# A change to a kernel

A Trainium2 kernel in raw Bass. Each change is traced through the code before it is run; then its result is given, and at the end why.

## The inputs

From the reference program:

~~~python
D_MODEL = 1024
BATCH = 1
SEQ = 256
DEPTH = 2
HEAD_DIM = 64
ATTN_SCALE = HEAD_DIM ** -0.5
SWA_HEADS = D_MODEL // 128
SWA_KV_HEADS = SWA_HEADS // 4
SWA_GROUP = SWA_HEADS // SWA_KV_HEADS
SWA_WINDOW = 128
SWA_BLOCK = 128
SC_WIDTH = D_MODEL // 2
SC_KSIZE = 3
MOBA_HEADS = D_MODEL // 128
MOBA_BLOCK = 256
MOBA_TOPK = 3
MOBA_QCHUNK = 32
N_ALIBI_HEADS = SWA_HEADS + MOBA_HEADS
FFN_HIDDEN = -(-8 * D_MODEL // (3 * 256)) * 256
ALPHA = (2 * DEPTH) ** 0.25
BETA = (8 * DEPTH) ** -0.25
LN_EPS = 1e-5
A_Q = SWA_HEADS * HEAD_DIM
A_KV = SWA_KV_HEADS * HEAD_DIM
C_QKV = MOBA_HEADS * HEAD_DIM
PROJ_SIZES = (A_Q, A_KV, A_KV,
              SC_WIDTH, SC_WIDTH, SC_WIDTH,
              C_QKV, C_QKV, C_QKV,
              D_MODEL, D_MODEL, D_MODEL)
PROJ_SPLITS = tuple(int(s) for s in np.cumsum(PROJ_SIZES)[:-1])
PROJ_WIDTH = int(sum(PROJ_SIZES))
CTX_LEN = 256
GRID_W = 64
EPS = 1e-6
HALF = 0.5
D_FF = 2816
N_ADA = 9
CONV_CH = 384
CONV_K = 31
N_HEADS = 8
def setup_inputs(seed=0):
    out = dict(first_inputs(seed))
    for name, value in second_inputs(seed + 1).items():
        if name != "x":
            out[name + "_2"] = value
    return out
def setup_inputs(seed=0):
    import zlib
    import numpy as np
    out = dict(_drawn_inputs(seed))
    spreads = {}
    factors = {'attn_sinks': 8.0,
     'ctx_2': 4.66,
     'g_ffn1_2': 8.0,
     'g_mix_2': 8.0,
     'b_dw_2': 32.433,
     'ln_g_conv_2': 46.503,
     'ln_b_conv_2': 51.507,
     'b_pw_conv_2': 32.049,
     'g_qnorm_2': 8.0,
     'w_uq_2': 2.749,
     'g_kvnorm_2': 8.0,
     'b_fourier_2': 31.445,
     'b_bgate_2': 24.105,
     'g_ffn2_2': 8.0,
     'g_final_2': 7.764}
    for name, (base, spread) in spreads.items():
        noise = np.random.default_rng([zlib.crc32(name.encode()), seed]).standard_normal(out[name].shape)
        drawn = base * np.exp(spread * noise) if base else spread * noise
        out[name] = jnp.asarray(drawn.astype(out[name].dtype))
    for name, factor in factors.items():
        out[name] = (out[name] * factor).astype(out[name].dtype)
    return out
~~~

## The kernel

This version passes the check below. Parts that the changes do not touch are left out, as marked.

~~~python
from contextlib import ExitStack
import numpy as np
import concourse.bass as bass
from concourse import mybir
ALU = mybir.AluOpType
ACT = mybir.ActivationFunctionType
F32 = mybir.dt.float32
F32R = mybir.dt.float32r
AX_X = mybir.AxisListType.X
P = 128
L = 2
D = 1024
DT = D // P
S = 256
QT = S // P
HD = 64
H = 8
FF = 2816
FT = FF // P
CHUNKS = [8, 8, FT - 16]
CHUNKS2 = [8, FT - 16, 8]
EARLY = 12
ALPHA = (2 * L) ** 0.25
BESIDE_UNITS = 36
GROUP = 4
GROUP_AT = [0, 7, 14, 21]
CONV_AT = {12: 0, 13: 1, 19: 2, 20: 3, 26: 4, 28: 5}
CONV_HIGH_AT = 27
APPLY_AT = {1: [1, 3, 5, 7], 2: [1, 4, 7, 10]}
TRI = 3 * P
LN_AT = [23, 9]
LN_EPS = 1e-5
EPS = 1e-6
SLOTS = 4
AHEAD = 3
SLOT = 8 * P
NADA = 9
CT = 3
TAPS = 31
PAD = TAPS // 2
ROPE = 32
QK = HD + ROPE
QLT, KVT = 3, 2
FG = 4
SLOPES = [2.0 ** (-8.0 * (i + 1.0) / (2 * H)) for i in range(2 * H)]
ADA_TILES = L * NADA * DT
# ... lines 47 to 52 stand in the diff
       [(j, LATENT) for j in range(9, 16)]]
LATENTS_IN = [EARLY + 5, 10]
class Follow:
    def __init__(self, sum_, root, inverse, spread, tiles):
        self.sum, self.root, self.inverse, self.spread, self.tiles = sum_, root, inverse, spread, tiles
DOWN = Follow(1, 2, 1, 2, {2: [0], 3: [1, 2], 4: [3], 5: [4, 5], 6: [6], 7: [7]})
UP = Follow(3, 3, 3, 4, {4: [0], 5: [1], 6: [2], 7: [3], 8: [4], 9: [5], 10: [6], 11: [7]})
INTO = Follow(3, 3, 3, 4, {4: [0], 5: [1], 6: [2], 7: [3], 8: [4], 9: [5], 10: [6], 11: [7]})
INTO_LAST = Follow(2, 2, 2, 3, {3: [0], 4: [1, 2], 5: [3, 4], 6: [5, 6], 7: [7]})
AT_CHANGE = {j: [j] for j in range(DT)}
def stages():
    out = []
    def swiglu(up, down, chunks):
        for c, n in enumerate(chunks):
            out.append((f"{up}{c}", [8] * (2 * n)))
            out.append((f"{down}{c}", [n] * 8))
    for l in range(L):
        out.append((f"qkv{l}", [8] * 18))
        out.append((f"bbb{l}", [8] * 12))
        out.append((f"gate{l}", [8] * 24))
        out.append((f"merge{l}", [4] * 24))
        out.append((f"out{l}", [8] * 8))
        swiglu(f"up{l}", f"down{l}", CHUNKS)
    for l in range(L):
        swiglu(f"fup1{l}", f"fdown1{l}", CHUNKS2)
        out.append((f"mix{l}", [8] * 16))
        out.append((f"kv{l}", [KVT] * 8))
        out.append((f"q{l}", [QLT] * H))
        out.append((f"four{l}", [8, 4] * DT))
        out.append((f"bm{l}", [8, 4, 8, CT] * DT))
        out.append((f"bout{l}", [8] * 8))
        swiglu(f"fup2{l}", f"fdown2{l}", CHUNKS2)
    return out
def passes():
    order = []
    for name, units in stages():
        every = [(name, j) for j in range(len(units))]
        if name in ("fup200", "fup110"):
            order += [(name + "c", every[:EARLY]), (name + "l", every[:EARLY]), (name, every[EARLY:])]
        elif name in ("fdown102", "bout0", "fdown202"):
            order += [(name + "c", every), (name, every)]
        elif name == "fdown112":
            order += [(name, every), (name + "c", every)]
        elif name[:3] == "mix":
            order.append((name, [every[j] for j, _ in MIX[int(name[3])]]))
        elif name == "fup100":
            order.append((name + "c", every))
            up = every
        elif name == "fdown100":
            order += [(name + "c", every), ("fup100", up), (name, every)]
        else:
            order.append((name, every))
    return order
class Plan:
    def __init__(self):
        self.start, self.count, self.kt, self.offset = {}, {}, [], []
        size, place, at = {}, {}, 0
        for name, units in stages():
            for j, kt in enumerate(units):
                size[name, j], place[name, j] = kt, at
                at += P * kt * P
        for name, units in passes():
            self.start[name], self.count[name] = len(self.kt), len(units)
            for unit in units:
                self.kt.append(size[unit])
                self.offset.append(place[unit])
        self.units = len(self.kt)
        self.ada, at, loads = {}, 0, [0] * 4
        self.ada_end = []
        for name, n in BESIDE.items():
            iters = self.count[name] // SLOTS
# ... lines 124 to 131 stand in the diff
    def freed(self, u):
        return u // SLOTS
class Tally:
    def __init__(self, eng, sem):
        self.eng, self.sem, self.n, self.per, self.it = eng, sem, 0, 0, 0
    def add(self, ins, k=1):
        ins.then_inc(self.sem, k)
        self.n += k
        return ins
    def wait(self, k=0):
        self.n += k
        self.eng.wait_ge(self.sem, self.n + self.per * self.it)
    def enter(self, it, per):
        self.it, self.per, self.at = it, per, self.n
    def leave(self, iters):
        assert self.n - self.at == self.per, (self.sem, self.n - self.at, self.per)
        self.n += self.per * (iters - 1)
        self.it = self.per = 0
class Heads:
    def __init__(self, l):
        self.streams = (0, 1) if l < L - 1 else (1,)
        self.per = QT * len(self.streams)
        self.steps = H * self.per
        self.places = {}
        for m in range(DT):
            first = self.per * (m + 1)
            self.places[2 * m] = first
            self.places[2 * m + 1] = min(first + self.per // 2, self.steps)
        self.first = 2 if l < L - 1 else 4
        self.queries = {j: (j - self.first) // 2 for j in range(self.first, H)}
    def at(self, n):
        return n // self.per, self.streams[n % self.per // QT], n % QT
    def units_at(self, n):
        return [k for k, at in self.places.items() if at == n]
    def queries_at(self, n):
        return [j for j, at in self.queries.items() if at == n]
    def closes(self, n):
        return n and n % (2 * self.per) == 0
def repeat(eng, iters, body, tallies):
    if iters <= 0:
        return
    if iters == 1:
        body(0)
        return
    with eng.Fori(0, iters) as i:
        for t, per in tallies:
            t.enter(i, per)
        body(i)
        for t, _ in tallies:
            t.leave(iters)
# ... lines 182 to 197 left out
def program(nc, xT, ctxT, w_stream, w_ada, c_d, par1_d, par2_d, cst0_d, cst1_d, cst2_d, dft_d, out):
    plan = Plan()
    U = plan.start
    T2 = 2 * S
    with ExitStack() as ctx:
        def sem(name):
            return ctx.enter_context(nc.semaphore(name))
        def sb(where, name, shape, dt=F32):
            return where.enter_context(nc.sbuf_tensor(name, shape, dt))
# ... lines 207 to 214 left out
        cs = sb(ctx, "cs", [P, 2, D])
# ... lines 216 to 228 left out
        big2 = sb(two, "big2", [P, DT, T2])
# ... lines 230 to 263 left out
        def over(name, before, shape, dt):
            with ExitStack() as place:
                sb(place, name + "_ahead", [P, before * T2])
                return sb(place, name, shape, dt)
# ... lines 268 to 295 left out
        def in_group(i, first, n=GROUP):
# ... lines 297 to 303 left out
        s_ada_land = [sem(f"ada_landed{s}") for s in range(4)]
        s_ada_sum = sem("ada_sums_ready")
# ... lines 306 to 354 left out
        ring = lambda name: ring2 if name[0] == "f" else ring1
        block = ctx.enter_context(nc.Block())
        def after(u):
            return s_free[u % SLOTS], plan.freed(u) + 1
        def after_at(u0, j, i, per):
            u = u0 + j
            return s_free[u % SLOTS], plan.freed(u) + 1 + per // SLOTS * i
        @block.sync
        def _(sp):
            def load(u, it=0, per=0):
                if u >= SLOTS:
                    sp.wait_ge(s_low, u - SLOTS + 1 + per * it)
                n = plan.kt[u] * P
                if per:
                    src = w_stream[bass.ds((plan.offset[u + per] - plan.offset[u]) * it + plan.offset[u], P * n)]
                else:
                    src = w_stream[plan.offset[u]:plan.offset[u] + P * n]
                sp.dma_start(raw[:, u % SLOTS, 0:n], src.rearrange("(p n) -> p n", p=P)).then_inc(s_land[u % SLOTS], 16)
            def run(u0, n, per):
                iters = n // per
                steps = {plan.offset[u + per] - plan.offset[u] for u in range(u0, u0 + n - per)}
                if len(steps) > 1:
                    iters = 1
                if iters > 1:
                    with sp.Fori(0, iters - 1) as i:
                        for j in range(per):
                            load(u0 + j, i, per)
                for u in range(u0 + max(iters - 1, 0) * per, u0 + n):
                    load(u)
            xin = xT.rearrange("p (t s) -> p t s", t=DT)
            load(0)
            for m in range(0, DT, 2):
                sp.dma_start(x1[:, m:m + 2, :], xin[:, m:m + 2, :]).then_inc(s_x[m // 2], 16)
                if m == 2:
                    load(1)
            for u in range(2, SLOTS):
                load(u)
            for name, n in plan.count.items():
# ... lines 393 to 405 left out
                    sp.wait_ge(s_used, U[name] + 1)
                    sp.dma_start(dft[:, 0:NDFT], dft_d).then_inc(s_dft, 16)
            for m in range(DT):
                sp.wait_ge(s_outv, m + 1)
                sp.dma_start(out[:, m * S:(m + 1) * S], big1[:, m, S:T2]).then_inc(s_out, 16)
            sp.wait_ge(s_out, 16 * DT)
        @block.gpsimd
        def _(pool):
            free = {"up00": ("merge0", 23), "up10": ("merge1", 23), "fup200": ("bout0c", 0)}
            rotations = {"fup102": 0, "fup112": 1}
            seams = {"fup102": (0, 1), "fup200": (0, 1), "fup202": (0, 1), "fup112": (1, 0)}
            added, squared = Tally(pool, s_add), Tally(pool, s_hsq)
            def add_squares(s):
                cols = slice(s * S, (s + 1) * S)
                for m in range(DT):
                    if m > 1:
                        added.wait()
                    squared.wait(1)
                    if m:
                        ins = nc.gpsimd.tensor_tensor(big1[:, 0, cols], big1[:, 0, cols], big1[:, m, cols], ALU.add)
                        if m < DT - 1:
                            added.add(ins)
                        else:
                            ins.then_inc(s_hsum, 1)
            def add_squares1():
                squared.wait(2)
                added.add(nc.gpsimd.tensor_tensor(lg[:, 0:2, :], lg[:, 0:2, :], lg[:, 2:4, :], ALU.add))
                for m in (1, 4, 5, 6):
                    if m > 1:
                        squared.wait(1)
                    added.wait()
                    ins = nc.gpsimd.tensor_tensor(lg[:, 0, :], lg[:, 0, :], lg[:, m, :], ALU.add)
                    if m < 6:
                        added.add(ins)
                    else:
                        ins.then_inc(s_hsum, 1)
            pool.wait_ge(s_used, SLOTS)
            pool.dma_start(cs[:, :, :], c_d.rearrange("p (s d) -> p s d", s=2)).then_inc(s_c, 16)
            for name, (first, per, _, _) in plan.ada.items():
                if name in free:
                    stage, j = free[name]
                    pool.wait_ge(*after(U[stage] + j))
                if name == "fup100":
                    pool.wait_ge(s_mid, DT)
                def load(r, i):
                    n = P * D
                    at = (first + r) * n
                    src = w_ada[at:at + n] if i is None else w_ada[bass.ds(per * n * i + at, n)]
# ... lines 454 to 466 stand in the diff
                            load(r, i)
                if name == "up02":
                    add_squares1()
                for s in seams.get(name, ()):
                    add_squares(s)
                if name in rotations:
                    l = rotations[name]
                    pool.wait_ge(s_used, U[f"kv{l}"] + 1)
                    pool.dma_start(big2[HD:QK, :, :], vt[HD:QK, 3, :].unsqueeze(1).to_broadcast([ROPE, H, T2])
                                   ).then_inc(s_kcopy, 16)
        @block.scalar
        def _(act):
            val, stat, turned, head, applied = (Tally(act, s) for s in (s_val, s_stat, s_turned, s_head, s_applied))
            sc = nc.scalar
            def high(u, it=0, per=0):
                if u >= plan.units:
                    return
                act.wait_ge(s_land[u % SLOTS], 16 * (u // SLOTS + 1) + 16 * (per // SLOTS) * it)
                if u >= SLOTS:
                    act.wait_ge(s_used, u - SLOTS + 1 + per * it)
                n = plan.kt[u] * P
                sc.copy(whi[:, u % SLOTS, 0:n], raw[:, u % SLOTS, 0:n]).then_inc(s_high, 1)
            def stream(u0, n, per, evac, tallies=(), then=None, ahead=False):
                iters = n // per
                if then is not None:
                    for j in range(n):
                        if ahead:
                            high(u0 + j + AHEAD)
                        evac(j % per, j // per)
                        if not ahead:
                            high(u0 + j + AHEAD)
                        then(j)
                    return
                def body(i):
                    for j in range(per):
                        if ahead:
                            high(u0 + j + AHEAD, i, per)
                        evac(j, i)
                        if not ahead:
                            high(u0 + j + AHEAD, i, per)
                repeat(act, iters - 1, body, tallies)
                for j in range(per):
                    if ahead:
                        high(u0 + n - per + j + AHEAD)
                    evac(j, iters - 1)
                    if not ahead:
                        high(u0 + n - per + j + AHEAD)
            def done(u0, j, i, per):
# ... lines 515 to 559 left out
            def hidden(name, c0, c1, sg, hid, ht, then=None, tile=0):
# ... lines 561 to 570 left out
                stream(u0, plan.count[name], 4, evac, then=then, ahead=True)
# ... lines 572 to 574 left out
            def root1():
                stat.wait(1)
                sc.activation(tok[:, 1, 0:QT], aux[:, 0:QT, 0], ACT.Sqrt, bias=ln_eps, scale=1.0 / D).then_inc(s_aval, 1)
# ... lines 578 to 589 left out
            def norm1(name, g, b):
# ... lines 591 to 594 left out
                for t in range(QT):
                    ins = sc.activation(tok[:, 1, t:t + 1], aux[:, t:t + 1, 0], ACT.Sqrt, bias=tok[:, 0, QT + t:QT + t + 1],
                                        scale=1.0 / D)
# ... lines 598 to 607 left out
            def half_square(s, m, u0=None):
                if u0 is not None:
# ... lines 610 to 612 left out
                ins.then_inc(s_nsq if u0 is None else s_hsq, 1)
            def half_root(s, at):
                stat.wait(1)
                sc.activation(tok[:, 1, QT * s:QT * s + QT], aux[:, at:at + QT, 0], ACT.Sqrt, bias=rms_eps,
                              scale=1.0 / D).then_inc(s_aval, 1)
# ... lines 618 to 647 left out
            for l in range(L):
# ... lines 649 to 651 left out
                for j in range(18):
# ... lines 653 to 657 left out
                    elif j >= 14:
# ... lines 659 to 669 left out
                for i in range(BESIDE_UNITS):
                    high(u1 + i + AHEAD)
                    done(u1, i, 0, 0)
                    to = bbb[:, i, :] if i < 12 else gates[(i - 12) // DT][:, (i - 12) % DT, :]
                    sc.copy(to, pair(u1, i)[:, 0:S]).then_inc(read(u1, i), 1)
# ... lines 675 to 696 left out
                for c, n in enumerate(CHUNKS):
# ... lines 698 to 707 left out
                    elif l == L - 1 and c == 1:
                        stream(U[f"down{l}{c}"], 8, 4, lambda j, i: None, then=beside_shift(1))
                    elif l < L - 1 and c == len(CHUNKS) - 1:
# ... lines 711 to 721 left out
            def norm2(l, which, c0, ready):
# ... lines 723 to 725 left out
                sc.activation(tok[:, 1, c0 // P:4], aux[:, c0 // P:4, 0], ACT.Sqrt, bias=rms_eps,
                              scale=1.0 / D).then_inc(s_aval, 1)
                if which is None:
# ... lines 729 to 738 left out
            def follow(l, which, s, f, before, silu=False):
                def then(j):
# ... lines 741 to 748 left out
                    for m in f.tiles.get(j, ()):
# ... lines 750 to 760 left out
            def ffn2(l, f, which, before):
# ... lines 762 to 767 left out
                elif before:
# ... lines 769 to 774 left out
                hidden2(up + "1", 0 if before is not None else S, T2)
                stream(U[down + "1"], 8, 4, lambda j, i: None)
                hidden2(up + "2", 0 if before is not None else S, T2)
# ... lines 778 to 842 left out
            for l in range(L):
# ... lines 844 to 853 left out
                for at, (j, (ca, cb)) in enumerate(MIX[l]):
# ... lines 855 to 862 left out
                    elif 9 <= j < 12:
                        sc.activation(acc[:, j - 9, ca:cb], src, ACT.Sigmoid).then_inc(read(u0, at), 1)
                    else:
                        to = (big1[:, j, ca:cb] if j < 2 else vt[:, j - 3, ca:cb] if j < 6 else
                              big2[:, 4 + j - 6, ca:cb] if j < 9 else big2[:, j - 12, ca:cb])
                        sc.copy(to, src).then_inc(read(u0, at), 1)
# ... lines 869 to 944 left out
        def _(dve):
# ... lines 946 to 948 left out
            def low(u, it=0, per=0):
                if u >= plan.units:
                    return
                dve.wait_ge(s_high, u + 1 + per * it)
                n = plan.kt[u] * P
                ve.tensor_tensor(wlo[:, u % SLOTS, 0:n], raw[:, u % SLOTS, 0:n],
                                 whi[:, u % SLOTS, 0:n].bitcast(F32), ALU.subtract).then_inc(s_low, 1)
            def stream(u0, n, per, evac, tallies=(), then=None, ahead=False, late=lambda j, i: None):
                iters = n // per
                if then is not None:
                    for j in range(n):
                        evac(j % per, j // per)
                        low(u0 + j + AHEAD)
                        late(j % per, j // per)
                        then(j)
                    return
                def body(i):
                    for j in range(per):
                        if ahead:
                            low(u0 + j + AHEAD, i, per)
                        evac(j, i)
                        if not ahead:
                            low(u0 + j + AHEAD, i, per)
                        late(j, i)
                repeat(dve, iters - 1, body, tallies)
                for j in range(per):
                    if ahead:
                        low(u0 + n - per + j + AHEAD)
                    evac(j, iters - 1)
                    if not ahead:
                        low(u0 + n - per + j + AHEAD)
                    late(j, iters - 1)
            def done(u0, j, i, per):
                dve.wait_ge(s_used, u0 + j + per * i + 1)
            def bank(u0, j):
                return banks[(u0 + j) % SLOTS]
            def read(u0, j):
                return s_free[(u0 + j) % SLOTS]
            def rest(dst, src, hi):
                ve.tensor_tensor(dst, src, hi.bitcast(F32), ALU.subtract).then_inc(s_split, 1)
            def chained(ins):
                step.add(ins)
                step.wait()
            nothing = lambda j, i: None
            norms, nhi = Tally(dve, s_first), Tally(dve, s_nhi)
            low(0)
            for m in range(DT):
                ahi.wait(1)
                rest(x1lo[:, m, :], x1[:, m, :], x1hi[:, m, :])
                if m == 3:
                    low(1)
            for u in range(2, AHEAD):
                low(u)
            def ada(name, j, i):
                first, per, loads, before = plan.ada[name]
                for o in range(2 * per):
# ... lines 1005 to 1011 stand in the diff
                    if not (isinstance(i, int) and first + o + i == 0):
                        dve.wait_ge(s_ada_sum, 2 * per * i + (2 * first + o))
                    out_ = waste2 if name[0] == "f" else waste1
                    ve.tensor_tensor_reduce(out_, ring(name)[r],
                                            cs[:, s, :].rearrange("p (a b) -> p a b", a=out_.shape[1]), 1.0, 0.0,
                                            ALU.mult, ALU.add, sums[:, o:o + 1]).then_inc(s_ada_sum, 1)
                if j == 3:
                    dve.wait_ge(s_ada_sum, 2 * per * i + 2 * (first + per))
                    ve.tensor_tensor(
                        mod[:, :, :, :].rearrange("p l t s -> p (l t) s")[:, bass.ds(per * i + first, per), :],
                        sums[:, 0:2 * per].rearrange("p (t s) -> p t s", s=2),
                        par2[:, bass.ds(per * i + (first + PAR2["b_ada"][0]), per)].unsqueeze(2)
                        .to_broadcast([P, per, 2]), ALU.add).then_inc(s_ada_mod, 1)
            def logits1(l, g, k):
                kind, sm = kind_of(g)
                hh = GROUP * (g % 2) + k
                score.wait(1)
                if g >= 2:
                    dve.wait_ge(s_turned, 2 * H * l + GROUP * (g - 2) + k + 1)
                slope = SLOPES[hh if kind == "a" else H + hh]
                cols = logit_cols(g, k)
                chained(ve.scalar_tensor_tensor(logits[:, cols], dist[kind], -slope * HD ** 0.5,
                                                banks[4 + hh % 2][:, 0:TRI], ALU.mult, ALU.add))
                ve.tensor_reduce(peak[:, GROUP * g + k, :], logits[:, cols].rearrange("p (b c) -> p b c", b=3), AX_X,
                                 ALU.max).then_inc(s_sread, 1)
            def biases1(l, g):
                kind, sm = kind_of(g)
                dve.wait_ge(s_sread, 2 * H * l + GROUP * (g + 1))
                r = slice(QT * GROUP * (g % 2), QT * GROUP * (g % 2 + 1))
                top = sm[:, 0, r].rearrange("p (h q) -> p h q", q=QT)
                pk = peak[:, GROUP * g:GROUP * (g + 1), :]
                if kind == "a":
                    sinks = p1("sinks", l, H * QT)[:, r]
                    step.add(ve.tensor_scalar(small[:, 3, r], sinks, HD ** 0.5, None, ALU.mult))
                step.add(ve.tensor_scalar(top[:, :, 0], pk[:, :, 0], 1.0, None, ALU.mult))
                chained(ve.tensor_tensor(top[:, :, 1], pk[:, :, 1], pk[:, :, 2], ALU.max))
                if kind == "a":
                    chained(ve.tensor_tensor(small[:, 0, r], small[:, 0, r], small[:, 3, r], ALU.max))
                    chained(ve.tensor_scalar(small[:, 1, r], small[:, 0, r], -HD ** -0.5, None, ALU.mult))
                    ve.tensor_tensor(small[:, 4, r], sinks, small[:, 1, r], ALU.add).then_inc(s_val, 1)
                else:
                    ve.tensor_scalar(smallc[:, 1, r], smallc[:, 0, r], -HD ** -0.5, None, ALU.mult).then_inc(s_val, 1)
            def scale1(g, k):
                kind, sm = kind_of(g)
                if k == 0:
                    r = slice(QT * GROUP * (g % 2), QT * GROUP * (g % 2 + 1))
                    aval.wait(QT * GROUP)
                    if kind == "a":
# ... lines 1060 to 1072 left out
            def attend1(l, i):
                for g, k in in_group(i, 9):
                    scale1(g, k)
                for g, k in in_group(i, 0):
                    logits1(l, g, k)
                for g, _ in in_group(i, 4, 1):
                    biases1(l, g)
                for first, half in ((13, 0), (15, 1)):
                    for g, _ in in_group(i, first, 1):
                        low1(g, half)
                if i in CONV_AT:
                    short_conv(l, CONV_AT[i])
            def short_conv(l, part):
                if part == 0:
                    dve.wait_ge(*after(U[f"bbb{l}"] + 11))
                    step.add(ve.tensor_tensor(bbb[:, 0:4, :], bbb[:, 0:4, :], bbb[:, 8:12, :], ALU.mult))
                elif part < 4:
                    w = p1("conv_w", l, 12)
                    step.wait()
                    k, d = 3 - part, part - 1
                    for j in range(4):
                        wk = w[:, 4 * k + j:4 * k + j + 1]
                        if d == 0:
                            ins = ve.tensor_scalar(bbb[:, 8 + j, :], bbb[:, j, :], wk, None, ALU.mult)
                        else:
                            ins = ve.scalar_tensor_tensor(bbb[:, 8 + j, d:S], bbb[:, j, 0:S - d], wk,
                                                          bbb[:, 8 + j, d:S], ALU.mult, ALU.add)
                        step.add(ins)
                elif part == 4:
                    step.wait()
                    ve.tensor_tensor(bbb[:, 8:12, :], bbb[:, 8:12, :], bbb[:, 4:8, :], ALU.mult).then_inc(s_val, 1)
                else:
                    ahi.wait(1)
                    rest(y1lo[:, 4:8, :], bbb[:, 8:12, :], y1hi[:, 4:8, :])
            def hidden(name, c0, c1, sg, hid, hi, lo, then=None, tile=0):
                u0 = U[name]
                def evac(j, i):
                    k = j // 2
                    if j % 2:
                        dve.wait_ge(*after_at(u0, j - 1, i, 4))
                        done(u0, j, i, 4)
                        ve.tensor_tensor(hid(k)[:, c0:c1], sg(k)[:, c0:c1], bank(u0, j)[:, c0:c1],
                                         ALU.mult).then_inc(read(u0, j), 1)
                def late(j, i):
                    k = j // 2
                    if j % 2:
                        ahi.wait(1)
                        t = 2 * i + (tile + k)
# ... lines 1121 to 1126 stand in the diff
                                 value.unsqueeze(2).to_broadcast([P, n, P]), ALU.mult).then_inc(s_dop, 1)
            def centre1():
                mean.wait(1)
                for m in range(0, DT, 2):
                    ve.scalar_tensor_tensor(x1[:, m:m + 2, :], banks[6][:, 0:S].unsqueeze(1).to_broadcast([P, 2, S]),
                                            -1.0 / D, x1[:, m:m + 2, :], ALU.mult, ALU.add).then_inc(s_val, 1)
            def variance1(m):
                if m == 0:
                    nsq.wait(1)
                    return
                nsq.wait(1)
                chained(ve.tensor_tensor(lg[:, 0:2, :], lg[:, 0:2, :], lg[:, m:m + 2, :], ALU.add))
                if m == DT - 2:
                    ve.tensor_tensor(lg[:, 0, :], lg[:, 0, :], lg[:, 1, :], ALU.add).then_inc(s_dop, 1)
            def inverse1():
                aval.wait(1)
                chained(ve.reciprocal(tok[:, 1, 0:QT], tok[:, 1, 0:QT]))
                diagonal(rs1, tok[:, 1, 0:QT], QT)
            def scaled1():
                mean.wait(1)
                for m in range(0, DT, 2):
                    ve.tensor_tensor(lg[:, m:m + 2, :], x1[:, m:m + 2, :],
                                     banks[7][:, 0:S].unsqueeze(1).to_broadcast([P, 2, S]), ALU.mult).then_inc(s_val, 1)
            def centre(m, n, by):
                wide = banks[6][:, 0:S].unsqueeze(1).to_broadcast([P, n, S])
                return ve.scalar_tensor_tensor(x1[:, m:m + n, :], wide, by, x1[:, m:m + n, :], ALU.mult, ALU.add)
            def norm1(name, first):
                u0 = U[name]
                half = -1.0 / (D // 2)
                def evac(r, i):
                    j = 4 * i + r
                    done(u0, j, 0, 0)
                    if j > 4:
                        step.wait()
                    if first:
                        ins = ve.scalar_tensor_tensor(x1[:, j, :], x1[:, j, :], ALPHA, bank(u0, j)[:, 0:S],
                                                      ALU.mult, ALU.add)
                    else:
                        ins = ve.tensor_tensor(x1[:, j, :], x1[:, j, :], bank(u0, j)[:, 0:S], ALU.add)
                    ins.then_inc(read(u0, j), 1)
                    if j in (1, 2, 3, 5, 6):
                        dve.wait_ge(*after(u0 + j))
                        if j in (2, 3, 6):
                            step.wait()
                        ins = ve.tensor_tensor(xsum, x1[:, j - 1, :] if j in (1, 5) else xsum, x1[:, j, :], ALU.add)
                        if j in (3, 6):
                            ins.then_inc(s_dop, 1)
                        else:
# ... lines 1175 to 1193 left out
                chained(ve.tensor_scalar(a, banks[7][:, 0:QT], 1.0 / D, None, ALU.mult))
# ... lines 1195 to 1198 left out
                for m in range(0, DT, 2):
                    chained(centre(m, 2, -1.0 / D))
# ... lines 1201 to 1233 left out
            def half_weight(l, which):
                w = 3 * which
                dve.wait_ge(s_ada_mod, plan.ada_iterations(DT * (NADA * l + w + 2)))
# ... lines 1237 to 1263 left out
            def half_tiles(l, which, s, at, rms):
                made = []
                def then(j):
                    tiles = at.get(j, ())
# ... lines 1268 to 1364 left out
            def norm2(l, which, c0):
                add_square(DT - 1, c0)
                if which is not None:
                    half_weight(l, which)
                aval.wait(1)
                t0 = c0 // P
                chained(ve.reciprocal(tok[:, 1, t0:4], tok[:, 1, t0:4]))
                diagonal(rs2[:, c0:T2], tok[:, 1, t0:4], 4 - t0)
                mean.wait(1)
                rms = banks[4][:, c0:T2]
                if which is None:
                    for m in range(DT):
                        ve.scalar_tensor_tensor(big1[:, m, c0:T2], h[:, m, c0:T2], p2("g_final", 0, DT)[:, m:m + 1],
                                                rms, ALU.mult, ALU.mult).then_inc(s_outv, 1)
                    return
                halves = [(s, slice(s * S, (s + 1) * S)) for s in range(c0 // S, 2)]
                for m in range(DT + 2):
                    if m < DT:
                        for s, cols in halves:
                            ins = ve.scalar_tensor_tensor(big1[:, m, cols], h[:, m, cols], scl[:, which, m, s:s + 1],
                                                          banks[4][:, cols], ALU.mult, ALU.mult)
                        ins.then_inc(s_val, 1)
                    if m >= 2:
                        ahi.wait(1)
                        for s, cols in halves:
                            ins = ve.scalar_tensor_tensor(ulo[:, m - 2, cols], big1[:, m - 2, cols],
                                                          mods(l, 3 * which)[:, m - 2, s:s + 1],
                                                          uhi[:, m - 2, cols].bitcast(F32), ALU.add, ALU.subtract)
                        ins.then_inc(s_split, 1)
            def add_square(m, c0):
                if m:
                    dve.wait_ge(s_dve, step.n)
                nsq.wait(1)
                if m:
                    ins = ve.tensor_tensor(big1[:, 0, c0:T2], big1[:, 0, c0:T2], big1[:, m, c0:T2], ALU.add)
                    if m < DT - 1:
                        step.add(ins)
                    else:
                        ins.then_inc(s_dop, 1)
            def update(name, c0, end, gate, c1=None, then=None):
                u0 = U[name]
                def evac(j, i):
                    done(u0, j, i, 4)
                    m = 4 * i + j
                    for s in range(c0 // S, end // S):
                        cols = slice(s * S, (s + 1) * S)
                        ins = ve.scalar_tensor_tensor(h[:, m, cols], bank(u0, j)[:, cols], gate(m, s), h[:, m, cols],
                                                      ALU.mult, ALU.add)
                    ins.then_inc(read(u0, j), 1)
                    if c1 is not None and m:
# ... lines 1415 to 1420 stand in the diff
            def gate_of(f):
                return lambda m, s: hgt[:, int(f) - 1, :, :].rearrange("p t s -> p (t s)")[:, bass.ds(2 * m + s, 1)]
            def mix_gate(l):
                return lambda m, s: mod[:, l, :, :].rearrange("p t s -> p (t s)")[:, bass.ds(2 * (5 * DT + m) + s, 1)]
            def half_gate(l, f):
                part = {"1": 2, "2": 8}[f]
                dve.wait_ge(s_ada_mod, plan.ada_iterations(DT * (NADA * l + part + 1)))
                chained(ve.tensor_scalar(hgt[:, int(f) - 1, :, :], mods(l, part), 0.5, None, ALU.mult))
            def seam(one_, other, s, gate, l, which):
                def columns_of(s):
                    return s * S, (s + 1) * S
                update(one_, *columns_of(s), gate, then=lambda j: None)
                half_weight(l, which)
                first = follow(l, which, s, DOWN)
                def then(j):
                    first(j)
                update(other, *columns_of(1 - s), gate, then=then)
            def ffn2(l, f, which, split):
                up, down = f"fup{f}{l}", f"fdown{f}{l}"
                if l == 0 and f == "1":
                    hidden2("fup100c", 0, S, to_second)
                    half_gate(l, f)
                    update("fdown100c", 0, S, gate_of(f), then=half_tiles(0, 0, 1, AT_CHANGE, banks[4]))
                    hidden2("fup100", S, T2)
                    update("fdown100", S, T2, gate_of(f))
                elif split:
                    hidden2(up + "0c", 0, S, follow(l, which, 1, UP))
                    hidden2(up + "0l", S, T2)
                    hidden2(up + "0", 0, T2, tile=EARLY // 2)
                    half_gate(l, f)
                    update(down + "0", 0, T2, gate_of(f))
                else:
                    hidden2(up + "0", S, T2)
                    half_gate(l, f)
                    update(down + "0", S, T2, gate_of(f))
                hidden2(up + "1", 0 if split else S, T2)
                update(down + "1", 0 if split else S, T2, gate_of(f))
                hidden2(up + "2", 0 if split else S, T2)
            class Convolution:
                def __init__(self, l, c0):
                    self.l, self.c0, self.at, self.last = l, c0, 0, [0] * CT
                def taps(self, n):
                    w, b = p2("w_dw", self.l, TAPS * CT), p2("b_dw", self.l, CT)
                    for _ in range(min(n, TAPS * CT - self.at)):
                        k, m = self.at // CT, self.at % CT
                        a = acc[:, m, self.c0:T2].rearrange("p (s t) -> p s t", t=S)
                        v = vpad[:, m, self.c0 // S:2, k:k + S]
                        wk = w[:, k * CT + m:k * CT + m + 1]
# ... lines 1469 to 1658 left out
        def _(pe):
# ... lines 1660 to 1662 left out
            def two_units(u, hi, lo, c0, c1, late=8, from_=split):
                n = plan.kt[u]
                def start(v):
                    pe.wait_ge(s_low, v + 1)
                    if plan.freed(v):
                        pe.wait_ge(s_free[v % SLOTS], plan.freed(v))
# ... lines 1669 to 1686 left out
            def two_units_normed(u, hi, lo, c0, c1):
                start = (lambda v: (pe.wait_ge(s_low, v + 1),
                                    plan.freed(v) and pe.wait_ge(s_free[v % SLOTS], plan.freed(v))))
                n = plan.kt[u]
# ... lines 1691 to 1728 left out
            def unit(u0, j, i, per, hi, lo, c0, c1, paired=False, fresh=False):
# ... lines 1730 to 1733 left out
                elif plan.freed(u):
                    pe.wait_ge(s_free[u % SLOTS], plan.freed(u) + per // SLOTS * i)
                for a in range(c0, c1, S):
                    cols = slice(a, a + S)
                    out_ = banks[u % (2 if paired else SLOTS)][:, cols]
                    for k in range(plan.kt[u]):
# ... lines 1740 to 1744 left out
                        ins = te.matmul(out_, wlo[:, u % SLOTS, w], hi(k)[:, cols], start=False,
                                        stop=k == plan.kt[u] - 1)
                ins.then_inc(s_used, 1)
            def units_v(u, n, hi, lo, tt):
                for v in range(u, u + n):
                    pe.wait_ge(s_low, v + 1)
                    pe.wait_ge(s_free[v % SLOTS], plan.freed(v))
                s = slice(u % SLOTS, u % SLOTS + n)
                assert s.stop <= SLOTS
                for t in range(tt):
# ... lines 1755 to 1757 left out
                    for k in range(plan.kt[u]):
# ... lines 1759 to 1761 left out
                        ins = te.matmul(out_, hi(k)[:, rows_], wlo[:, s, w], start=False,
                                        stop=k == plan.kt[u] - 1)
                ins.then_inc(s_used, n)
            def stream(u0, n, per, hi, lo, c0, c1, ready=False, late=8, from_=split, normed=False):
                iters = n // per
# ... lines 1767 to 1778 left out
                repeat(pe, iters - first, body, [])
# ... lines 1780 to 1819 left out
            def each(name, hi, lo, c0, c1, then, from_=None, late=8):
                u0, first = U[name], 0
                if from_ is not None:
# ... lines 1823 to 1826 left out
                for j in range(first, plan.count[name]):
# ... lines 1828 to 1848 left out
            for l in range(L):
# ... lines 1850 to 1855 left out
                for j in range(2, 18):
                    if j == 5:
                        units_v(u0 + j, 1, hi_, lo_, QT)
                    elif j >= 14:
# ... lines 1860 to 1904 left out
            def ffn2(l, f, split_):
# ... lines 1906 to 1915 left out
                elif split_:
# ... lines 1917 to 1992 left out
            for l in range(L):
# ... lines 1994 to 2017 left out
                u0, units = U[f"mix{l}"], plan.count[f"mix{l}"]
# ... lines 2019 to 2044 left out
                for j in range(8):
                    if j < 4:
                        unit(u0, j, 0, 0, kvh, kvl, 0, T2)
                    elif j % 2 == 0:
# ... lines 2049 to 2077 left out
def tiles(w, cols=P):
    k, n = w.shape
    return np.ascontiguousarray(w.reshape(k // P, P, n // cols, cols).transpose(2, 1, 0, 3)).reshape(n // cols, -1)
def by_feature(v):
    return np.moveaxis(v.reshape(v.shape[:-1] + (v.shape[-1] // P, P)), -1, 0).reshape(P, -1)
SWAP = np.arange(ROPE) ^ (ROPE // 4)
def weight_stream(a):
    out = []
    for l in range(L):
        w = a["w_in"][l]
        q = w[:, 0:512].reshape(D, 2, 4, HD).transpose(0, 2, 1, 3).reshape(D, 512)
# ... lines 2089 to 2144 left out
def layouts(a):
    def tokens(x):
        return np.ascontiguousarray(x.reshape(S, DT, P).transpose(2, 1, 0)).reshape(P, -1)
    c = np.broadcast_to(np.concatenate([a["c_ctx_2"].reshape(-1), a["c_2"].reshape(-1)]), (P, 2 * D))
# ... lines 2149 to 2155 left out
    return {"xT": tokens(a["x"]), "ctxT": tokens(a["ctx_2"]), "w_stream": weight_stream(a),
            "w_ada": a["w_ada_2"].transpose(0, 2, 1).reshape(-1), "c": c, "par1": par1,
            "par2": par2, "cst0": c0, "cst1": c1, "cst2": c2, "dft": dft}
def kernel(**inputs):
# ... lines 2160 to 2165 left out
    args = [nc.dram_tensor(f"in_{n}", v.shape, _mybir.dt.from_np(v.dtype), kind="ExternalInput").ap()
# ... lines 2167 to 2171 left out
    return _np.ascontiguousarray(got.reshape(P, DT, S).transpose(2, 1, 0)).reshape(1, S, D)
~~~

## The check

Each version is built for the chip and then run in the instruction-level simulator with its race detector on. The run must end, and the outputs must be finite and agree with the reference within bounds. A version can fail by a data race, a semaphore race, a deadlock, NaN or inf, wrong values, a read of memory that it has not written, or a refusal by the build. The simulator fills memory that was never written with NaN and refuses most reads of bytes that still belong to an earlier tile.

## Change 1, to the kernel above

~~~diff
--- before.py
+++ after.py
@@ -47,6 +47,7 @@
 BESIDE = {"up00": 1, "up01": 2, "up02": 2, "up10": 1, "up11": 1, "up12": 1, "fup100": 1, "fdown100": 1, "fup101": 4,
           "fdown101": 3, "fup102": 4, "fup200": 3, "fdown200": 4, "fup201": 4, "fup202": 4, "fup110": 4, "fdown110": 4,
           "fup111": 4, "fup112": 3}
+ALTERNATE = 2
 CTX, LATENT, BOTH = (0, S), (S, 2 * S), (0, 2 * S)
 MIX = [[(j, CTX) for j in range(EARLY)] + [(j, LATENT) for j in range(EARLY)] + [(j, BOTH) for j in range(EARLY, 16)],
        [(j, LATENT) for j in (0, 1, 3, 4, 5, 6, 7, 8)] + [(0, CTX), (1, CTX), (2, BOTH)] +
@@ -124,8 +125,8 @@
             self.ada[name] = (at, n, tuple(loads), len(self.ada_end))
             self.ada_end += [at + n * (i + 1) for i in range(iters)]
             at += n * iters
-            for s in range(n):
-                loads[s] += iters
+            for s in range(ALTERNATE if n == 1 else n):
+                loads[s] += iters // ALTERNATE if n == 1 else iters
         assert at == ADA_TILES
     def ada_iterations(self, tiles):
         return sum(e < tiles for e in self.ada_end) + 1
@@ -454,13 +455,25 @@
                     to = ring(name)[r]
                     pool.dma_start(to, src.rearrange("(p a b) -> p a b", p=P,
                                                      a=to.shape[1])).then_inc(s_ada_land[r], 16)
+                def load_single(i):
+                    n, r = P * D, i % ALTERNATE
+                    to = ring(name)[r]
+                    pool.dma_start(to, w_ada[(first + i) * n:(first + i + 1) * n].rearrange(
+                        "(p a b) -> p a b", p=P, a=to.shape[1])).then_inc(s_ada_land[r], 16)
                 if first:
                     pool.wait_ge(s_ada_sum, 2 * first)
-                for r in range(per):
-                    load(r, None)
+                for r in range(ALTERNATE if per == 1 else per):
+                    if per == 1:
+                        load_single(r)
+                    else:
+                        load(r, None)
                 if name in ("up00", "up10"):
                     add_squares1()
-                if plan.count[name] > SLOTS:
+                if per == 1:
+                    for i in range(ALTERNATE, plan.count[name] // SLOTS):
+                        pool.wait_ge(s_ada_sum, 2 * (first + i + 1 - ALTERNATE))
+                        load_single(i)
+                elif plan.count[name] > SLOTS:
                     with pool.Fori(1, plan.count[name] // SLOTS) as i:
                         for r in range(per):
                             pool.wait_ge(s_ada_sum, 2 * per * i + 2 * (first + r + 1 - per))
@@ -1005,7 +1018,11 @@
                     if o * 4 // (2 * per) != j:
                         continue
                     r, s = o // 2, o % 2
-                    if s == 0:
+                    if per == 1:
+                        r = i % ALTERNATE
+                    if s == 0 and per == 1:
+                        dve.wait_ge(s_ada_land[r], 16 * (loads[r] + i // ALTERNATE + 1))
+                    elif s == 0:
                         dve.wait_ge(s_ada_land[r], 16 * i + 16 * (loads[r] + 1))
                     if o == 0 and not (isinstance(i, int) and before + i == 0):
                         dve.wait_ge(s_ada_mod, i + before)
@@ -1121,6 +1138,8 @@
                         rest(lo[:, t, c0:c1], hid(k)[:, c0:c1], hi[:, t, c0:c1])
                     if name in plan.ada:
                         ada(name, j, i)
+                if plan.ada.get(name, (0, 0))[1] == 1 and then is None:
+                    then = lambda j: None
                 stream(u0, plan.count[name], 4, evac, [(ahi, 2)], then, late=late)
             def diagonal(dst, value, n):
                 ve.tensor_tensor(dst.rearrange("p (t c) -> p t c", t=n), ident.unsqueeze(1).to_broadcast([P, n, P]),
@@ -1415,6 +1434,8 @@
                         add_square(m - 1, c1)
                     if name in plan.ada:
                         ada(name, j, i)
+                if plan.ada.get(name, (0, 0))[1] == 1 and then is None:
+                    then = lambda j: None
                 stream(u0, 8, 4, evac, then=then)
             def hidden2(name, c0, c1, then=None, tile=0):
                 hidden(name, c0, c1, lambda k: pp[:, k, :], lambda k: pp[:, 2 + k, :], yhi, ylo, then, tile)
~~~

### Trace

1. The hunks in order.
   - `ALTERNATE = 2` is a new constant.
   - `Plan` changes how `loads[s]` advances when `n == 1`: two entries, each by `iters // ALTERNATE`.
   - Pool adds `load_single(i)`, which writes `ring(name)[i % 2]` and increments `s_ada_land[i % 2]`. For `per == 1` two loads are issued up front and the rest from a Python loop waiting on `s_ada_sum`.
   - The vector function `ada` takes `r = i % ALTERNATE` and waits on `s_ada_land[r]` for `16 * (loads[r] + i // ALTERNATE + 1)`.
   - `hidden` and `update` pass a dummy `then` for `per == 1`, so their streams are unrolled.

2. Which stages have `n == 1`? `BESIDE` gives up00, up10, up11, up12, fup100 and fdown100. `iters = self.count[name] // SLOTS`. With `CHUNKS = [8, 8, 6]`, up00, up10 and up11 have 16 units and 4 iterations. up12 has 12 units and 3 iterations. With `CHUNKS2 = [8, 6, 8]`, fup100 has 16 units and 4 iterations; fdown100 has 8 units and 2. One count is odd, which matters for the integer division.

3. Is `i` always a Python integer where `i % ALTERNATE` is formed? `hidden` and `update` replace a missing `then`. In the vector `stream`, `if then is not None:` runs `evac(j % per, j // per)`, `low(u0 + j + AHEAD)`, `late(j % per, j // per)`, `then(j)`, with no `repeat`. Iterations are 0, 1, 2, 3 as plain integers. The order of evac, low and late equals that of the unrolled final trip. `ahi` was counted two per trip through `repeat`; here each `ahi.wait(1)` adds its own one, so 16 units still give 8. The unroll closes.

4. Does the up-front load overwrite anything still being read? `pool.wait_ge(s_ada_sum, 2 * first)` requires both reductions of every earlier tile. At up10, `first` is 18 (4 + 8 + 6), so the wait is for 36. Both slots are idle by then as far as these reductions go. Whether ring bytes in slot 1 alias another tensor rests on allocation lines left out; nothing printed shows a conflict.

5. The later loads, for a four-trip stage: `i = 2` waits for `2 * (first + 1)`, which means both reductions of trip 0, the previous tenant of slot 0, are complete. `i = 3` waits for `2 * (first + 2)`, which covers trip 1 and slot 1. In up12, `i = 2` is the last. fdown100 has two trips, so `range(2, 2)` is empty. The writes never overtake the reads, and no wait asks for a reduction that depends on the load it delays. No cycle appears here.

6. Reduction indices for `per == 1`: `o` is 0 and 1, taken at `j = 0` and `j = 2`. The first waits for the slot to land; the second uses the same `r`, since `r = i % ALTERNATE` is set for both. `sums[:, o:o + 1]` and the `mod` addition at `j == 3` keep their old indexing and waits. Those close.

7. Now the landing counts. Each load adds 16 to its slot's semaphore; the Trainium skill's DMA page says only the full 16 means that all the data has landed, so the wait must name the right multiple. By hand, real loads against `loads` for slots 0 and 1:
   - up00, trips 0 to 3: real 2, 2; counted 2, 2.
   - up01, per 2, 4 trips: real 6, 6; counted 6, 6.
   - up02, per 2, 3 trips: real 9, 9; counted 9, 9.
   - up10: 11, 11; counted 11, 11.
   - up11: 13, 13; counted 13, 13.
   - up12: trips 0 and 2 go to slot 0, trip 1 to slot 1, so real 15, 14. The plan adds `3 // 2 = 1` to each: counted 14, 14.

   Slot 0 is one short from here on.

8. Are up12's own waits right? It starts from 13, 13. Trip 0 waits for 16 * 14 = 224 on slot 0, trip 1 for 224 on slot 1, trip 2 for 16 * (13 + 1 + 1) = 240 on slot 0. The third is met by the fifteenth load, its own. So up12 itself is ordered, and the fault starts with the next user.

9. fup100 takes `loads = (14, 14, ...)`, with `first` 29. Trip 0 on slot 0 waits for `16 * (14 + 0 + 1)` = 240. The semaphore already stands at 240 after up12's trip 2. The DMA into `ring2[0]` for fup100 trip 0 is the sixteenth load and brings it to 256. Does another wait order the vector read after that DMA? The other waits in `ada` are on `s_ada_mod` and `s_ada_sum`, both raised by vector instructions; the printed lines name no other wait for this load. The pool's `s_mid` wait delays the DMA and does not order the reader. The read of `ring2[0]` is therefore unordered with the DMA writing it.

10. Trip 1 on slot 1 waits for 240, its fifteenth load, which is correct. Trip 2 on slot 0 waits for `16 * (14 + 1 + 1)` = 256, met by trip 0's load. The load for trip 2 would make 272, and is issued only after trip 0's reductions. So the reduction may use trip 0's tile or meet the DMA in flight. Each later stage reading slot 0 inherits the same shortfall: fdown100 starts at 16, 16 against real 17, 16.

11. Could this be a hang, since the count is off? It is low, so waits are met early and never left unmet. Could the semaphore itself be raced? Each value is reached by slot 0's loads, which the `s_ada_sum` waits keep one at a time; the wait simply names the preceding load. Stale or unwritten bytes are possible consequences if timing is unlucky, but the missing order exists whatever the timing.

12. Weighing: unrolling, overwrite protection and indices hold on the printed lines. The odd trip count of up12 leaves slot 0's landing count one DMA short, and from fup100 onward the vector reductions read ring slot 0 with no order against the DMA filling it. That is certain on every schedule, while wrong values depend on timing. The forecast is a data race reported by the detector.

Verdict before the run: it fails with a data race (chance of passing: 4 in 100).

### Result

The version failed with a data race.

~~~text
RaceCondition: Single-core race (core 0)
READ(big2) without proper synchronization with prior op WRITE(big2) that updates ada_landed0 to 256, but this READ only waited on ada_landed0 >= 240. The prior op is SDMA packets on SWDGE queue 0 (qPoolDynamic) engines 0,1,2,3,4,5,6,7,8,9,10,11,12,13,14,15 (#30 on engine 0).
Prior Instruction I-2791 :  PL DMACopy wait:S[ada_sums_ready]>=58 out=[dt.float32@big2_set+2048:[[4096, 128], [1, 1024]]] in=[dt.float32@in_w_ada_set+3801088:[[1024, 128], [1, 1024]]] queue=qPoolDynamic mode=Copy oob_is_err=True cce_op=AluOpType.bypass single_packet=False ant_dge_precooked=False  update:S[ada_landed0]+=16
Current Instruction I-10658 : DVE TENSOR_TENSOR_REDUCE wait:S[ada_sums_ready]>=58 out=[dt.float32@acc_set:[[1536, 128], [1, 1024]], dt.float32@ada_sums_set:[[8, 128], [1, 1]]] in=[dt.float32@big2_set+2048:[[4096, 128], [1, 1024]], dt.float32@cs_set:[[2048, 128], [1, 1024]], 0, 1] isa_opcode=174 verify=True op_name=TENSOR_TENSOR_REDUCE rd1_en=True subdim=0 shape=CustomDveShape.TTSS imm2=0.0 row=1 perf_max=0 stateful=False 
~~~

## Trying a fix

Steps 7 and 9 found it: the read of `big2` waits for `ada_landed0 >= 240`, while its own DMA raises it to 256. `iters // ALTERNATE` drops up12's odd load; slot 0 must count two and slot 1 one, at the plan line from which every later wait takes its base.

~~~diff
--- before.py
+++ after.py
@@ -127,5 +127,5 @@
             at += n * iters
             for s in range(ALTERNATE if n == 1 else n):
-                loads[s] += iters // ALTERNATE if n == 1 else iters
+                loads[s] += (iters + ALTERNATE - 1 - s) // ALTERNATE if n == 1 else iters
         assert at == ADA_TILES
     def ada_iterations(self, tiles):
~~~

Three trips now add 2 and 1, four add 2 and 2, two add 1 and 1. `fup100` starts from 15 and 14, so its slot 0 waits are 256 and 272, each raised by its own load, and later stages inherit exact counts. No wait exceeds what the loads supply. The remaining risk is the earlier use of `ring(name)[1]` in `fup100`, whose allocation is left out; the `s_mid` wait likely covers it. Chance of passing: 88 in 100.

The patched version passed the check.

The pass confirms the corrected landing counts and the alternation over all stages in the simulator; the patched version was not run on a chip. The patch cures the fault: it adds no wait and gives up no part of the change. The forecast's "the `s_mid` wait likely covers it" guessed at lines left out; the pass found no conflict on slot 1 but does not show which wait prevents one.

## Why change 1 failed

The deciding rule is in the Trainium skill's DMA page: data has landed only at that DMA's full increment, so, where nothing else orders the read after the load, its wait has to ask for no less than the count that its own load reaches. Before the change every load of a `per == 1` stage went to slot 0, and `loads[s] += iters` credited exactly those loads, whether the trip count was odd or even. A chip would be exposed to stale reads as well.

The trace in hindsight. The forecast was right. Step 7 decided it, by tallying real against planned loads per slot, and step 9 carried the tally to the unordered read. One clause of step 11 is false: from fup100 on the `s_ada_sum` waits do not keep slot 0's loads one at a time, because trip 0's reductions wait only for 240 and can finish before its load has landed, so the load for trip 2 can be issued with that one still in flight. Step 4 left the ring's allocation open because those lines are not printed; the pass of the patched version settles that for the simulator only. The stale tile suspected in step 10 for trip 2, and the shortfall at fdown100 (16 planned against 17 real on slot 0), follow from the code but were not observed, since the checker stopped at fup100's first read.

To carry over. When loads that went to one slot are changed to alternate between slots, tally each slot's real DMA count across all stages, and test the odd trip count, where a floor division loses the extra load of the first slot.
